# A change to a kernel

A Trainium2 kernel in raw Bass. Each change is traced through the code before it is run; then its result is given, and at the end why.

## The inputs

From the reference program:

~~~python
D_MODEL = 1024
BATCH = 1
SEQ = 1024
DEPTH = 2
DEC_BATCH = 8
DEC_SEQ = 4
PAST_LEN = 4096
PAGE_SIZE = 128
N_MIXERS = 2
N_ATTN_LAYERS = (DEPTH + 1) // 2
N_MLSTM_LAYERS = DEPTH // 2
N_META = 16
EPS = 1e-6
ATT_HEADS = 16
ATT_KV_HEADS = 4
ATT_GROUP = ATT_HEADS // ATT_KV_HEADS
ATT_HEAD_DIM = D_MODEL // ATT_HEADS
WINDOW = 128
ATT_BLOCK = 128
NUM_BUCKETS = 32
MAX_DISTANCE = 128
ML_HEADS = 4
ML_DK = (D_MODEL // 2) // ML_HEADS
ML_DV = D_MODEL // ML_HEADS
ML_CHUNK = 64
GATE_SOFTCAP = 15.0
D_FF = 4 * D_MODEL
kernel_name = "hybrid_swa_sink_mlstm_decoder_step"
~~~

The reference program's inputs, by name, type and shape:

~~~text
x_prompt: float32 [1, 1024, 1024]
x_sample: float32 [8, 4, 1024]
cache_k: float32 [1, 8, 128, 4, 64]
cache_v: float32 [1, 8, 128, 4, 64]
state_C: float32 [1, 8, 4, 128, 256]
state_n: float32 [1, 8, 4, 128]
state_m: float32 [1, 8, 4]
meta_tokens: float32 [16, 1024]
rel_table: float32 [32, 16]
norm_mix: float32 [2, 1024]
norm_mlp: float32 [2, 1024]
attn_w_qkv: float32 [1, 1024, 1536]
attn_q_norm: float32 [1, 64]
attn_k_norm: float32 [1, 64]
attn_sinks: float32 [1, 16]
attn_w_o: float32 [1, 1024, 1024]
mlstm_w_in: float32 [1, 1024, 3072]
mlstm_w_gate: float32 [1, 1024, 8]
mlstm_b_gate: float32 [1, 8]
mlstm_out_norm: float32 [1, 1024]
mlstm_w_out: float32 [1, 1024, 1024]
mlp_w_up: float32 [2, 1024, 4096]
mlp_w_down: float32 [2, 4096, 1024]
~~~

## The kernel

This version passes the check below. Parts that the changes do not touch are left out, as marked.

~~~python
from contextlib import ExitStack
import numpy as np
import concourse.bass as bass
from concourse import mybir
F32 = mybir.dt.float32
F32R = mybir.dt.float32r
ACT = mybir.ActivationFunctionType
ALU = mybir.AluOpType
AX = mybir.AxisListType.X
P = 128
D = 1024
KC = D // P
SEQ, META, NB, NS = 1024, 16, 8, 4
SAMPLE = NB * NS
BLK = 128
NBLK = SEQ // BLK
# ... lines 17 to 20 left out
TP = 3 * TG
TG1 = COL_M // 3
TILES = NBLK + 1
LAST = SAMPLE + META
EPS = 1e-6
QH, KH, HD, WIN = 16, 4, 64, 128
# ... lines 27 to 83 left out
def shape_constants():
# ... lines 85 to 93 left out
    own = (js // NS == ts // NS) & (js <= ts)
    c["own_causal"] = np.where(own, 0.0, NEG).astype(np.float32)
# ... lines 96 to 122 left out
def build(nc, a, out, scratch):
    with ExitStack() as ctx:
# ... lines 125 to 130 left out
        WLO = WHI + 16384
# ... lines 132 to 172 left out
        v_tok = at("v_tok", R0 + 8608, [P, TILES, KH * HD])
        bias = at("bias", R0 + 8608 + 9216, [P, QH, 2 * BLK])
        v_meta = at("v_meta", R0 + 8608 + 9216 + 16384, [META, KH * HD])
# ... lines 176 to 191 left out
        ps = ctx.enter_context(nc.psum_tensor("ps", [P, 8, 512], F32))
# ... lines 193 to 197 left out
        def rstd1(rows=slice(0, P)):
# ... lines 199 to 258 left out
        def chunk_mms(slot, k, kc, cols, bank, hi, lo, k_of, start, stop, w=TG):
            wh = w_hi[:, slot, :].rearrange("p (k n) -> p k n", k=kc)[:, k, cols]
            wl = w_lo[:, slot, :].rearrange("p (k n) -> p k n", k=kc)[:, k, cols]
# ... lines 262 to 271 left out
        def w_block(w, slot, k, kc, cols):
            return w[:, slot, :].rearrange("p (k n) -> p k n", k=kc)[:, k, cols]
        def pass_hi(slot, k, kc, cols, bank, hi, start, width):
            for i, w in enumerate((w_hi, w_lo)):
                for g in range(3):
                    c = slice(g * width, group_end(g, width))
                    nc.tensor.matmul(ps[:, bank + g, 0:c.stop - c.start], w_block(w, slot, k, kc, cols),
                                     hi[:, k, c], start=start and i == 0, stop=False)
        def pass_lo(slot, k, kc, cols, bank, lo, stop, width):
            for g in range(3):
                c = slice(g * width, group_end(g, width))
                last = nc.tensor.matmul(ps[:, bank + g, 0:c.stop - c.start], w_block(w_hi, slot, k, kc, cols),
# ... lines 284 to 400 left out
        for half in range(2):
            small += [(qk_gain[HD * half:HD * half + HD, 0:1], a["attn_q_norm"].rearrange("a d -> d a")),
                      (qk_gain[HD * half:HD * half + HD, 1:2], a["attn_k_norm"].rearrange("a d -> d a"))]
# ... lines 404 to 427 left out
        def turn_x_pe(pe, c):
            x_tile_wait(pe, c)
            n = x_rows(c)
            for half in range(2):
                if c in turn_free:
                    taken, count = turn_free[c][half]
                    pe.wait_ge(taken, count)
                for f in range(4):
                    last = nc.tensor.transpose(ps[:, turn_banks[c][half], f * P:f * P + n],
                                               tok(c)[:, (4 * half + f) * P:(4 * half + f + 1) * P], ident[0:n, 0:n])
                last.then_inc(xt_ready, 1)
        def take_x(eng, c, half):
            n = x_rows(c)
            eng.wait_ge(xt_ready, 2 * c + half + 1)
            src = ps[:, turn_banks[c][half], :].rearrange("p (f n) -> p f n", f=4)[:, :, 0:n]
            return x[:, 4 * half:4 * half + 4, c * P:c * P + n], src
# ... lines 444 to 661 left out
        def v_edge_pool(pool, half):
            if half:
# ... lines 664 to 732 left out
        def qkv_side_dve(dve, u, groups=range(3)):
            for g in groups:
# ... lines 735 to 741 left out
                else:
# ... lines 743 to 747 left out
                    nc.vector.tensor_copy(
                        v_tok[0:n, 4 * g:4 * g + tiles, u * P:(u + 1) * P],
# ... lines 750 to 755 left out
        def qkv_dve(dve):
            for u in range(2, 12):
# ... lines 758 to 769 left out
                if u == V_UNITS + 1:
                    dve.wait_ge(v_taken, 3)
                    nc.vector.tensor_copy(v_meta[:, 0:P], v_tok[SAMPLE:LAST, 0, 0:P]).then_inc(vmeta_done, 1)
# ... lines 773 to 787 left out
        def turns_dve(dve, n):
            src = ps[:, 6 + n % 2, 2 * BLK:4 * BLK]
            if V_TURNS <= n < CACHE_TURNS:
                t0 = 2 * (n - V_TURNS)
                nr, tiles = (P, 2) if t0 + 2 <= NBLK else (HD, 1)
                nc.vector.tensor_copy(v_tok[0:nr, t0:t0 + tiles, P:2 * P],
# ... lines 794 to 799 left out
        def last_meta_dve(dve):
            dve.wait_ge(v_taken, V_TAKEN)
            nc.vector.tensor_copy(v_meta[:, P:2 * P], v_tok[SAMPLE:LAST, 0, P:2 * P]).then_inc(vmeta_done, 1)
        def v_cross(sp, gp):
# ... lines 804 to 808 left out
            sp.dma_start(v_nat[0:HD, gp, :, :], v_tok[HD:P, 0:NBLK, gp * P:gp * P + HD]).then_inc(att_in, 16)
            sp.dma_start(v_nat[HD:P, gp, :, :], v_tok[0:HD, 1:NBLK + 1, gp * P + HD:gp * P + P]).then_inc(att_in, 16)
        def caches_v(sp):
# ... lines 812 to 816 left out
            sp.dma_start(last_v[0:HD, :], v_tok[HD:P, NBLK - 1, :]).then_inc(kv_out, 16)
            sp.dma_start(last_v[HD:BLK, :], v_tok[0:HD, NBLK, :]).then_inc(kv_out, 16)
            for b in range(NB):
                sp.dma_start(out[5][0, b, WIN - NS:WIN].rearrange("s h d -> s (h d)"),
                               v_tok[NS * b:NS * b + NS, 0, :]).then_inc(kv_out, 16)
# ... lines 822 to 838 left out
        def head_of(step, k):
            return 8 * (step // 2) + 4 * (k % 2) + 2 * (step % 2) + k // 2
# ... lines 841 to 856 left out
        NG = 4 * TILES
        P_BUFS = 4
        LAG, READY = 4, 2
        SPREAD_AT, BUILD_AT = NG // 2, NG // 2 + 4
# ... lines 861 to 866 left out
        v_nat = at("v_nat", WLO + 4096 * (10 % 4), [P, 2, NBLK, HD])
# ... lines 868 to 876 left out
        t_done, pT_ready, pv_done = sem("t_done"), sem("pT_ready"), sem("pv_done")
        o_hi_done, o_taken, vmeta_done = sem("o_hi_done"), sem("o_taken"), sem("vmeta_done")
# ... lines 879 to 891 left out
                return prob[p_buf(n)][0:META, 0:4 * META].rearrange("p (k s) -> p k s", k=4)
            return prob_all(n)[:, :].rearrange("p (k s) -> p k s", k=4)
        def probT_of(n):
            return probT[n % 3][:, :]
        def sink_at(step, k):
            return 4 * step + 2 * (k % 2) + k // 2
        def main_at(k):
            return HD * (k % 2)
        def edge_at(k):
            return BLK * (1 - k % 2)
        def scores_of(n, k):
            return ps[:, 2 * (n % 2) + k % 2, 2 * BLK * (k // 2):2 * BLK * (k // 2) + SEEN]
        def bias_of(n, step, k):
            h = head_of(step, k)
            if n % TILES == 0:
                return bias[0:META, h, BLK:BLK + META]
            return bias[:, h, 0:SEEN] if k % 2 else bias[:, h, HD:HD + SEEN]
        def block_of(n):
            step, b = divmod(n, TILES)
            return (COL_M, META, step, b) if b == 0 else (BLK * (b - 1), BLK, step, b)
        def unseen_pool(pool):
            pool.wait_ge(line_out, 16)
            nc.gpsimd.memset(unseen[:, :], NEG).then_inc(pool_made, 1)
        def att_block_scores_pe(n):
            qc, nq, step, b = block_of(n)
            gp, ip = divmod(step, 2)
            for i in range(2):
                for half, par, to, kc, w in ((0, 1, 0, -BLK, SEEN), (1, 0, 0, -HD, SEEN), (1, 1, HD, -HD, BLK),
                                             (0, 0, 0, -HD, BLK), (1, 1, 0, HD, HD), (0, 0, BLK, -BLK, HD)):
                    rows, qs = slice(HD * par, HD * par + HD), slice(HD * half, HD * half + HD)
                    last = nc.tensor.matmul(scores_of(n, 2 * i + par)[qs, to:to + w],
                                            q[rows, 4 * gp + 2 * ip + i, qc:qc + BLK][:, qs],
                                            kn[rows, gp, qc + kc:qc + kc + w], start=True, stop=True)
            return last
        def att_scores_pe(pe, n):
            qc, nq, step, b = block_of(n)
            gp, ip = divmod(step, 2)
            if n == 1:
                pe.wait_ge(pool_made, 4)
            if n >= 2:
                pe.wait_ge(s_taken, n - 1)
            if b >= 2:
                att_block_scores_pe(n).then_inc(s_done, 1)
                return
            for k in range(4):
                rows = slice(HD * (k % 2), HD * (k % 2) + HD)
                lhsT = q[rows, 4 * gp + 2 * ip + k // 2, qc:qc + nq]
                if b == 0:
                    last = nc.tensor.matmul(scores_of(n, k)[0:nq, 0:nq], lhsT, kn[rows, gp, qc:qc + nq],
                                            start=True, stop=True)
                    continue
                o = scores_of(n, k)[:, main_at(k):main_at(k) + BLK]
                if b == 1:
                    nc.tensor.matmul(o[:, 0:HD - META], ones[rows, :], unseen[rows, 0:HD - META], start=True, stop=True)
                    nc.tensor.matmul(o[:, HD - META:HD], lhsT, kn[rows, gp, COL_M:COL_M + META], start=True, stop=True)
                    nc.tensor.matmul(o[:, HD:BLK], lhsT, kn[rows, gp, qc:qc + HD], start=True, stop=True)
            if b:
                for half, kc in enumerate((qc - BLK, qc + HD)):
                    for k in range(4):
                        rows = slice(HD * (k % 2), HD * (k % 2) + HD)
                        qs = slice(HD * half, HD * half + HD)
                        o = scores_of(n, k)[qs, edge_at(k):edge_at(k) + HD]
                        if kc < 0:
                            nc.tensor.matmul(o, ones[rows, qs], unseen[rows, :], start=True, stop=True)
                        else:
                            last = nc.tensor.matmul(o, q[rows, 4 * gp + 2 * ip + k // 2, qc:qc + BLK][:, qs],
                                                    kn[rows, gp, kc:kc + HD], start=True, stop=True)
            last.then_inc(s_done, 1)
        def att_transpose_pe(pe, n):
            qc, nq, step, b = block_of(n)
            pe.wait_ge(prob_ready, n + 1)
            if n >= 1:
                pe.wait_ge(pT_ready, n)
            for k in range(4):
                pr = prob_of(n, k)
                if b:
                    pr = pr[:, main_at(k):main_at(k) + BLK]
                last = nc.tensor.transpose(ps[0:nq, 4, BLK * k:BLK * k + nq], pr, ident[0:nq, 0:nq])
            if b:
                for i in range(2):
# ... lines 972 to 978 stand in the diff
                pe.wait_ge(o_taken, n - 1)
            turns_pe(pe, n)
            if n == 0:
                pe.wait_ge(vmeta_done, 1)
            if n == 2 * TILES:
                pe.wait_ge(v_taken, V_TAKEN)
                pe.wait_ge(vmeta_done, 2)
# ... lines 986 to 994 stand in the diff
                if b == 0:
                    last = nc.tensor.matmul(o[rows, :, 0:nq], v_meta[:, cols], own[0:nq, par:4:2, 0:nq],
# ... lines 997 to 1014 stand in the diff
                att_scores_pe(pe, 0)
            elif i == 1:
                qkv_side_pe(pe, V_LAST - 1, 0)
            elif i == 2:
                att_scores_pe(pe, 1)
                qkv_side_pe(pe, V_LAST - 1, 1)
            else:
                qkv_side_pe(pe, V_LAST - 1, 2)
        def att_pe(pe):
            for n in range(2, NG + 6, 2):
                if 6 <= n < NG + LAG:
                    att_transpose_pe(pe, n - 4)
                if n == NG:
                    turn_k_pe(pe, 0)
                    turn_k_pe(pe, 1)
                if n == NG + 2:
                    sample_scores_pe(pe)
                if n < NG:
                    if n == 3 * TILES - 1:
                        pe.wait_ge(qk_normed, 30)
                    att_scores_pe(pe, n)
                    att_scores_pe(pe, n + 1)
                if n == 2:
                    pe.wait_ge(qk_ln, 30)
                    pe.wait_ge(out_free, V_LAST + 1)
                    att_transpose_pe(pe, 0)
# ... lines 1041 to 1050 stand in the diff
        def att_softmax_dve(dve, n):
            qc, nq, step, b = block_of(n)
            b3 = p_buf(n)
            st = stat[0:nq, b3, :, :]
            dve.wait_ge(s_done, n + 1)
            if n >= P_BUFS:
                dve.wait_ge(t_done, n - P_BUFS + 1)
            if n == 3:
                dve.wait_ge(out_free, V_LAST + 1)
            if n == P_BUFS:
                dve.wait_ge(qk_sum, 30)
            w = SEEN if b else META
            for k in range(4):
                last = nc.vector.tensor_tensor_reduce(
                    out=prob_of(n, k), in0=scores_of(n, k)[0:nq, 0:w], in1=bias_of(n, step, k), scale=-1.0,
                    scalar=nsinks[0:nq, sink_at(step, k):sink_at(step, k) + 1], op0=ALU.add, op1=ALU.min,
                    accum_out=st[:, 1, k:k + 1])
            last.then_inc(s_taken, 1)
        def att_logit_pool(pool, n):
            qc, nq, step, b = block_of(n)
            st = stat[0:nq, p_buf(n), :, :]
            pool.wait_ge(s_taken, n + 1)
            logit, least = (st[:, j, :].rearrange("p (i a) -> p i a", i=2) for j in (2, 1))
            nc.gpsimd.tensor_tensor(logit, sinks[0:nq, 4 * step:4 * step + 4].rearrange("p (a i) -> p i a", a=2), least, ALU.add
                                    ).then_inc(logit_done, 1)
        def att_exp_act(act, n):
            qc, nq, step, b = block_of(n)
            b3 = p_buf(n)
            st = stat[0:nq, b3, :, :]
            act.wait_ge(s_taken, n + 1)
            for k in range(4):
                pr = prob_of(n, k)
                nc.scalar.activation(pr, pr, ACT.Exp, scale=-1.0, bias=st[:, 1, k:k + 1],
                                     accum_out=st[:, 3, k:k + 1])
            act.wait_ge(logit_done, n + 1)
            nc.scalar.activation(esink[0:nq, b3, :], st[:, 2, :], ACT.Exp).then_inc(exp_done, 1)
        def att_den_pool(pool, n):
            nq = block_of(n)[1]
            b3 = p_buf(n)
            st = stat[0:nq, b3, :, :]
            pool.wait_ge(exp_done, n + 1)
            nc.gpsimd.tensor_tensor(st[:, 3, :], st[:, 3, :], esink[0:nq, b3, :], ALU.add).then_inc(den_done, 1)
        def att_den_dve(dve, n):
            nq = block_of(n)[1]
            st = stat[0:nq, p_buf(n), :, :]
            dve.wait_ge(den_done, n + 1)
            nc.vector.reciprocal(st[:, 4, :], st[:, 3, :]).then_inc(rden_done, 1)
        def att_scale_pool(pool, n):
            qc, nq, step, b = block_of(n)
            b3 = p_buf(n)
            pool.wait_ge(rden_done, n + 1)
            pr = probs_of(n)
            w = SEEN if b else META
            nc.gpsimd.tensor_tensor(pr, pr, stat[0:nq, b3, 4, :].unsqueeze(2).to_broadcast([nq, 4, w]),
                                    ALU.mult).then_inc(prob_ready, 1)
        def att_pT_act(act, n):
            qc, nq, step, b = block_of(n)
            act.wait_ge(t_done, n + 1)
            if n >= 3:
                act.wait_ge(pv_done, n - 2)
            if b:
                src, dst = ps[:, 4:6, :].rearrange("p b s -> p (b s)")[:, 0:6 * BLK], probT_of(n)
            else:
                src = ps[0:nq, 4, :].rearrange("p (k s) -> p k s", k=4)[:, :, 0:nq]
                dst = probT_of(n)[0:nq, 0:4 * BLK].rearrange("p (k s) -> p k s", k=4)[:, :, 0:nq]
            nc.scalar.activation(dst, src, ACT.Copy).then_inc(pT_ready, 1)
        def o_views(n):
            qc, nq, step, b = block_of(n)
            gp, ip = divmod(step, 2)
            c = 4 * gp + 2 * ip
            src = ps[:, 6 + n % 2, 0:2 * BLK].rearrange("p (i s) -> p i s", i=2)[:, :, 0:nq]
            return src, o_hi[:, c:c + 2, qc:qc + nq], o_lo[:, c:c + 2, qc:qc + nq]
        def att_o_dve(dve, n):
            src, hi, lo = o_views(n)
            dve.wait_ge(pv_done, n + 1)
            nc.vector.tensor_copy(hi, src).then_inc(o_hi_done, 1)
            turns_dve(dve, n)
            dve.wait_ge(o_hi_done, n + 1)
            nc.vector.tensor_tensor(lo, src, hi.bitcast(F32), ALU.subtract).then_inc(o_taken, 1)
        def att_first_act(act):
# ... lines 1131 to 1135 left out
        def att_act(act):
            for n in range(READY + 1, NG + LAG):
                if n in (3, 4):
                    att_pT_act(act, n - 3)
                if n >= LAG + 2:
                    att_pT_act(act, n - LAG)
                if n <= NG:
                    att_exp_act(act, n - 1)
                if n == NG + 1:
# ... lines 1145 to 1155 left out
        def att_dve(dve):
            for n in range(2, NG + 6, 2):
# ... lines 1158 to 1161 left out
                if n < NG:
                    att_softmax_dve(dve, n)
                if n == NG:
                    turn_k_dve(dve, 0)
                    turn_k_dve(dve, 1)
                if READY < n <= NG:
                    att_den_dve(dve, n - 1)
                if n < NG:
# ... lines 1170 to 1172 left out
                if n == NG:
                    turn_k_dve(dve, 2)
                if n < NG:
                    att_den_dve(dve, n)
                if n == CACHE_TURNS + LAG + 1:
# ... lines 1178 to 1192 left out
        small += [(s_sink[64 * half:64 * half + 64, 0:1],
                   bass.AP(a["attn_sinks"].tensor, 0, [[1, QH], [0, NS], [1, 1]])) for half in range(2)]
# ... lines 1195 to 1199 left out
        def sample_loads(sp):
# ... lines 1201 to 1204 left out
            for half in range(2):
                sp.dma_start(s_bias[64 * half:64 * half + 64, :],
                               line_src(BLK - 1, [[BLK * LINE, QH], [LINE - 1, NS], [1, WIN + NS]])
                               ).then_inc(kc_in, 16)
        def spread_dve(dve):
# ... lines 1210 to 1214 left out
            for gp in range(2):
                for par in range(2):
                    g = 2 * gp + par
                    rows = slice(HD * par, HD * par + HD)
# ... lines 1219 to 1221 left out
        def turn_k_pe(pe, j):
            if j == 0:
                pe.wait_ge(kc_in, 64)
                pe.wait_ge(s_taken, NG - 1)
# ... lines 1226 to 1252 left out
        def sample_scores_pe(pe):
            pe.wait_ge(s_taken, NG)
            pe.wait_ge(k_copied, 4)
            pe.wait_ge(q_spread, 5)
            for t in range(4):
                for c, ncol, keys in ((0, WIN, lambda gp, b: kcT[:, gp, b, :]),
                                      (WIN, SAMPLE, lambda gp, b: kn[:, gp, COL_S:COL_M])):
                    for gp in range(2):
                        for half in range(2):
                            b = 2 * t + half
                            c0 = 256 * (t % 2) + c
                            o = ps[64 * half:64 * half + 64, 2 + t // 2, c0:c0 + ncol]
# ... lines 1265 to 1307 left out
        def sample_values_pe(pe):
            pe.wait_ge(sp_copied, 2)
            own = pnT[:, :, :].rearrange("p t (h r) -> p t h r", h=2)
            for gp in range(2):
                cols = slice(P * gp, P * gp + P)
                nc.tensor.matmul(ps[:, 6, 256 * gp:256 * gp + 256], v_tok[0:SAMPLE, 0, cols],
                                 own[:, :, :, 32 * gp:32 * gp + 32], start=True, stop=False)
                for b in range(NB):
                    r = 64 * (b % 2) + 32 * gp
                    last = nc.tensor.matmul(ps[:, 6, 256 * gp + 32 * b:256 * gp + 32 * b + 32], v_c[:, b, cols],
                                            pcT[:, b // 2, r:r + 32], start=False, stop=b == NB - 1)
            last.then_inc(s_turns, 1)
        def sample_o(gp, par):
            rows = slice(HD * par, HD * par + HD)
# ... lines 1322 to 1324 left out
            return src[:, :, par], hi, lo
# ... lines 1326 to 1341 left out
        def reload_x(sp):
            sp.wait_ge(s_taken, NG)
# ... lines 1344 to 1358 left out
        def wo_pe(pe):
            pe.wait_ge(w_lo_ready, U_WO + 1)
            pe.wait_ge(o_taken, NG - TILES + 4)
            group_pe(pe, U_WO, N_WO, 0, o_hi, o_lo, TG)
            pe.wait_ge(o_taken, NG - TILES + 7)
            group_pe(pe, U_WO, N_WO, 1, o_hi, o_lo, TG)
            pe.wait_ge(o_taken, NG)
# ... lines 1366 to 1395 left out
        def since(name, layer, count):
            return count + (SHARED.get(name, NG) + layer * PER_LAYER[name])
# ... lines 1398 to 1468 left out
        def mlp_sp(sp, layer, u0):
# ... lines 1470 to 1483 left out
            for half in range(2):
                slot = (r + 2 + half) % 2
                sp.dma_start(raw_k4[:, slot, :, :], down[:, 4 * i:4 * i + 4, 512 * half:512 * half + 512]
# ... lines 1487 to 1660 left out
        def mlp_act(act, layer, u0, n0, prefetch, norm=None):
# ... lines 1662 to 1672 left out
            for j in range(4):
                if j == 0:
# ... lines 1675 to 1677 left out
                    continue
# ... lines 1679 to 1873 left out
        def downs_pe(pe, layer, u0, n0, turns, units):
            _, w, _ = mlp_cols(layer)
            ups = 4 * layer
            for j in range(4, units):
                pe.wait_ge(w_lo_ready, u0 + j + 1)
                slot = (u0 + j) % 4
                for c in range(2):
# ... lines 1881 to 1885 left out
                    cols, bank = slice(P * c, P * c + P), out_banks(n0 + o)
                    early = 3 if o == 0 else 4
                    for k in range(early):
                        if o == 0:
                            pe.wait_ge(act_split, ups + k + 1)
                        pass_hi(slot, k, 4, cols, bank, act_hi, k == 0, w)
                        if turns:
                            turns(4 + o, k)
                    for k in range(early):
                        last = pass_lo(slot, k, 4, cols, bank, act_lo, k == 3, w)
                        if turns:
                            turns(4 + o, 4 + k)
                    for k in range(early, 4):
                        pe.wait_ge(act_split, ups + k + 1)
                        pass_hi(slot, k, 4, cols, bank, act_hi, False, w)
                        last = pass_lo(slot, k, 4, cols, bank, act_lo, True, w)
# ... lines 1902 to 1990 left out
        SK_STEP, SK_OUT, SK_HI, SK_LO = NG, 16, 1, 8
# ... lines 1992 to 2036 left out
        def gates_dve2(dve):
            step = [1]
            def do(ins):
                step[0] += 1
                ins.then_inc(gate_dve, 1)
                dve.wait_ge(gate_dve, step[0])
# ... lines 2043 to 2073 left out
            return step[0]
# ... lines 2075 to 2099 left out
        def s_loads(sp):
            sp.wait_ge(rows_out, 64)
            sp.wait_ge(out_ready, N_IN + 1)
            cols = [[TP, MH], [1, SAMPLE], [1, 1]]
            sp.dma_start(sc[:, 0:1], line_src(2 * MH * TP + COL_S, cols), allow_slow_non_contiguous=True
                         ).then_inc(s_in, 16)
            sp.dma_start(sc[:, 1:2], line_src(3 * MH * TP + COL_S, cols), allow_slow_non_contiguous=True
# ... lines 2107 to 2271 left out
        def og_load(sp):
            sp.wait_ge(out_ready, N_OUT)
            sp.wait_ge(og_out, 16 * (KC - 1))
            for i, cols in enumerate(OG_PARTS):
                sp.dma_start(og[:, 0:KC - 1, cols], scratch["og"][:, 0:KC - 1, cols]).then_inc(og_in[i], 16)
# ... lines 2277 to 2282 left out
        def hview(bank, n, rows=P):
# ... lines 2284 to 2367 left out
        def qs_pool(pool, c):
# ... lines 2369 to 2373 left out
            qc = qk[:, 0:MH, BLK * (c - 1):BLK * c]
            nc.gpsimd.tensor_tensor(qc, qc, w, ALU.mult).then_inc(qs_ready, 1)
# ... lines 2376 to 2582 left out
        def s_turn_pe(pe):
            pe.wait_ge(s_y, 1)
            for half in range(2):
                last = nc.tensor.transpose(ps[:, 6, P * half:P * half + P], y_s[:, P * half:P * half + P], ident)
# ... lines 2587 to 2856 left out
        def y_store_pair(sp, g, cols):
            if g < 4:
                t = 2 * g
                sp.dma_start(out[0][0, t * P:t * P + 2 * P, cols].rearrange("(t p) d -> p t d", p=P),
                             y_st[:, t:t + 2, cols]).then_inc(y_out, 16)
            else:
                sp.dma_start(out[1].rearrange("b s d -> (b s) d")[:, cols], y_st[0:SAMPLE, NBLK, cols]
# ... lines 2864 to 2939 left out
        def _(pool):
# ... lines 2941 to 2947 left out
            for n in range(NG + 1):
                if n:
                    att_den_pool(pool, n - 1)
                if n < NG:
# ... lines 2952 to 3057 left out
~~~

## The check

Each version is built for the chip and then run in the instruction-level simulator with its race detector on. The run must end, and the outputs must be finite and agree with the reference within bounds. A version can fail by a data race, a semaphore race, a deadlock, NaN or inf, wrong values, a read of memory that it has not written, or a refusal by the build. The simulator fills memory that was never written with NaN and refuses most reads of bytes that still belong to an earlier tile.

## Change 1, to the kernel above

~~~diff
--- before.py
+++ after.py
@@ -972,7 +972,7 @@
                     e = 2 * SEEN * i + BLK
                     last = nc.tensor.transpose(ps[:, 5, BLK * i:BLK * i + BLK], prob_all(n)[:, e:e + BLK], ident)
             last.then_inc(t_done, 1)
-        def att_values_pe(pe, n):
+        def att_values_ready_pe(pe, n):
             qc, nq, step, b = block_of(n)
             gp, ip = divmod(step, 2)
             if n >= 2:
@@ -986,9 +986,12 @@
             pe.wait_ge(pT_ready, n + 1)
             if n in (1, 2 * TILES + 1):
                 pe.wait_ge(att_in, 16 * 16 + (32 if n == 1 else 64))
-            o = ps[:, 6 + n % 2, 0:2 * BLK].rearrange("p (i s) -> p i s", i=2)
-            own = probT_of(n)[:, 0:4 * BLK].rearrange("p (k s) -> p k s", k=4)
-            edge = probT_of(n)[:, 4 * BLK:6 * BLK].rearrange("p (i s) -> p i s", i=2)
+        def outs_of(n):
+            return ps[:, 6 + n % 2, 0:2 * BLK].rearrange("p (i s) -> p i s", i=2)
+        def att_own_values_pe(n):
+            qc, nq, step, b = block_of(n)
+            gp = step // 2
+            o, own = outs_of(n), probT_of(n)[:, 0:4 * BLK].rearrange("p (k s) -> p k s", k=4)
             for par in range(2):
                 rows = slice(HD * par, HD * par + HD)
                 cols = slice((2 * gp + par) * HD, (2 * gp + par) * HD + HD)
@@ -997,18 +1000,32 @@
                                             start=True, stop=True)
                 else:
                     nc.tensor.matmul(o[rows, :, :], v_tok[:, b - 1, cols], own[:, par:4:2, :], start=True, stop=False)
-            if b:
-                for half in range(1 if b == 1 else 0, 2):
-                    for par in range(2):
-                        rows = slice(HD * par, HD * par + HD)
-                        cols = slice((2 * gp + par) * HD, (2 * gp + par) * HD + HD)
-                        qs = slice(HD * half, HD * half + HD)
-                        if half == 0:
-                            v = v_nat[rows, gp, b - 2, :] if par == 0 else v_tok[rows, b - 2, cols]
-                        else:
-                            v = v_tok[rows, b, cols] if par == 0 else v_nat[rows, gp, b - 1, :]
-                        last = nc.tensor.matmul(o[rows, :, qs], v, edge[rows, :, qs], start=False, stop=half == 1)
+            if b == 0:
+                last.then_inc(pv_done, 1)
+        def att_edge_values_pe(n):
+            qc, nq, step, b = block_of(n)
+            gp = step // 2
+            o, edge = outs_of(n), probT_of(n)[:, 4 * BLK:6 * BLK].rearrange("p (i s) -> p i s", i=2)
+            if b == 0:
+                return
+            for half in range(1 if b == 1 else 0, 2):
+                for par in range(2):
+                    rows = slice(HD * par, HD * par + HD)
+                    cols = slice((2 * gp + par) * HD, (2 * gp + par) * HD + HD)
+                    qs = slice(HD * half, HD * half + HD)
+                    if half == 0:
+                        v = v_nat[rows, gp, b - 2, :] if par == 0 else v_tok[rows, b - 2, cols]
+                    else:
+                        v = v_tok[rows, b, cols] if par == 0 else v_nat[rows, gp, b - 1, :]
+                    last = nc.tensor.matmul(o[rows, :, qs], v, edge[rows, :, qs], start=False, stop=half == 1)
             last.then_inc(pv_done, 1)
+        def att_pair_values_pe(pe, rounds):
+            for n in rounds:
+                att_values_ready_pe(pe, n)
+            for n in rounds:
+                att_own_values_pe(n)
+            for n in rounds:
+                att_edge_values_pe(n)
         def att_first_pe(pe, i):
             if i == 0:
                 pe.wait_ge(out_free, V_LAST)
@@ -1041,10 +1058,8 @@
                     att_transpose_pe(pe, 1)
                 if 6 <= n < NG + LAG:
                     att_transpose_pe(pe, n - 3)
-                if n >= 6:
-                    att_values_pe(pe, n - 5)
-                if 4 <= n < NG + LAG:
-                    att_values_pe(pe, n - 4)
+                if n >= 4:
+                    att_pair_values_pe(pe, [j for j in (n - 5, n - 4) if 0 <= j < NG])
                 if n == NG:
                     turn_k_pe(pe, 2)
                     turn_k_pe(pe, 3)
~~~

### Trace

1. The hunks in diff order.
 - Hunk 1 renames `att_values_pe` to `att_values_ready_pe`. It keeps the waits (`o_taken`, `vmeta_done`, `v_taken`, `pT_ready`, `att_in`) and `turns_pe`.
 - Hunk 2 adds `outs_of` (PSUM bank 6 + n % 2, columns 0:256) and `att_own_values_pe` (reads `probT_of(n)`, `v_tok`, `v_meta`).
 - Hunk 3 gives `pv_done` an increment in the own part when b == 0, moves the edge matmuls into `att_edge_values_pe` with its own `pv_done` increment, and adds `att_pair_values_pe`: ready for all rounds, then own for all, then edge for all.
 - Hunk 4 replaces the two calls for n - 5 and n - 4 in `att_pe` by one pair call.

2. Do the rounds still cover 0 to 35 once each? TILES is NBLK + 1 = 9 and NG = 36, so n runs 2, 4, ..., 40. At n = 4 the list is [0], since -1 is filtered; the old code also did only 0. At n = 6 it is [1, 2]; at n = 22, [17, 18]; at n = 38, [33, 34]; at n = 40, [35], because 36 fails `0 <= j < NG`. The old guards gave the same set.

3. Are the new names and operands sound? In the own part, `last` is bound only under b == 0 and used only under b == 0. In the edge part, b == 0 returns before `last` is needed, and half 1 always runs otherwise. `gp = step // 2` equals the old divmod result. Operands, slices and start/stop flags are the old ones, so no operand rule changes.

4. Does interleaving two rounds harm accumulation? The Trainium skill's PSUM page says a matmul with `first_mm` clears the written bits of the whole 2 KiB bank over the quadrants it writes. In pair (n - 5, n - 4), n is even, so n - 5 is odd and uses bank 7 while n - 4 uses bank 6. The order is own into 7, own into 6, edge into 7, edge into 6. No start=True in bank 6 clears bits of bank 7. If `turns_pe` writes the columns 256:512 that `turns_dve` reads, it does so in its own round's bank before that round's own part, as before; its body is left out. Accumulation holds.

5. Can moving the n - 4 waits ahead of the n - 5 matmuls close a cycle? `o_taken` for round n - 4 needs n - 5 increments, meaning rounds 0 to n - 6. For 18 that is 17, so round 16, whose values were issued in pair (15, 16). `pT_ready` for 18 needs 19, and `att_transpose_pe(pe, 19)` at n = 22 already waited `pT_ready` 19. `att_pT_act` of 18 needs `pv_done` 16, that of 19 needs 17; both come from rounds up to 16. These waits close.

6. Round 18 is also `n == 2 * TILES`, with `pe.wait_ge(v_taken, V_TAKEN)` and `pe.wait_ge(vmeta_done, 2)`. Those waits now stand before round 17's matmuls. If `last_meta_dve` came after `att_o_dve(17)` on the Vector queue, this would hang. Its place and the value of CACHE_TURNS are in lines left out, so nothing printed shows that cycle.

7. Is probT still held long enough in the ordinary case? `probT[n % 3]` gives three buffers. Rounds 17, 18 and 19 use 2, 0 and 1. The writer of round n waits `pv_done` n - 2, meant to say that rounds 0 to n - 3 have finished. That meaning rests on `pv_done` rising in round order.

8. Does `pv_done` rise in round order? For an ordinary pair such as (1, 2), both have b > 0, so the edge parts increment 1 then 2. Now the b == 0 rounds: 0, 9, 18, 27.
 - Round 0 is alone at n = 4.
 - Round 9 is first in pair (9, 10) at n = 14: own(9) increments to 10, edge(9) returns, edge(10) increments to 11. Order kept.
 - Round 27 is first in (27, 28): same.
 - Round 18 is second in pair (17, 18) at n = 22. Round 17 has step 1, b = 8, so it has an edge part.

9. Pair (17, 18) by hand. Rounds 0 to 16 leave `pv_done` at 17. The PE queue then holds:
 - own(17): two matmuls into bank 7, start=True, stop=False, no increment;
 - own(18): two matmuls into bank 6 from `v_meta`, and `if b == 0: last.then_inc(pv_done, 1)`, so `pv_done` becomes 18;
 - edge(17): four matmuls into bank 7, the last incrementing to 19;
 - edge(18): returns.

 The increment to 18 thus fires when own(18) completes, before any edge(17) matmul has finished.

10. Who waits for 18? `att_o_dve(dve, 17)` does `dve.wait_ge(pv_done, n + 1)`, which is 18, then `nc.vector.tensor_copy(hi, src)` with src = bank 7, columns 0:256, all partitions. It is released by round 18's increment. The four edge matmuls `o[rows, :, qs]` write those same bank 7 columns. Is there another wait on the Vector side? `o_hi_done` is the Vector engine's own semaphore and follows the copy; `pv_done` is the only printed link from PE to this read. PE's program order does not order Vector's read after later matmuls. So the copy in `att_o_dve(17)` and edge(17) touch the same PSUM bank with nothing between them. The Trainium skill's PSUM page calls a PE write beside a Vector read of one bank and quadrant a collision that the hardware neither arbitrates nor stalls.

11. A second victim: `att_pT_act(act, 20)` waits `pv_done` 18 and writes `probT[2]`, the buffer edge(17) reads. The same early increment releases it, though `t_done` for round 20 comes from a transpose issued at n = 24, after edge(17) in the PE queue, and matmuls complete in program order there. That second access is therefore ordered by `t_done`; only the PSUM read is exposed.

12. Is this better called a semaphore race? All `pv_done` increments shown come from PE in program order, and MATMULs complete in order by the skill's TensorE page, so the 18th is always own(18)'s. The wait is met by one definite increment, just the wrong one. Round 18's own reader waits 19, which is edge(17)'s increment, after own(18), so it is safe.

13. Weighing. The count, flag and bank checks hold, and the possible hang at round 18's moved waits rests on unseen lines. The swapped `pv_done` increments at pair (17, 18) leave the Vector read of bank 7 unordered with edge(17)'s writes on every schedule. Half-summed outputs could follow, but the race detector should meet the unordered accesses first. The forecast is a data race on PSUM bank 7.

Verdict before the run: it fails with a data race (chance of passing: 4 in 100).

### Result

The version failed with a data race.

~~~text
PsumBankConflict: PSUM bank conflict (core 0): DVE READ(ps) and the earlier PE WRITE(ps) both use PSUM bank 7, partitions 0-31, and nothing orders them: the earlier instruction is PE instruction #1522 and engine DVE is only synchronized with PE instructions through #1519.
Prior Instruction I-8160 :  PE Matmult out=[dt.float32@ps_set+3648:[[4096, 64], [128, 2], [1, 64]]] in=[dt.float32@probT2_111_set+576:[[768, 64], [128, 2], [1, 64]], dt.float32@v_tok_84_set+2048:[[2304, 64], [1, 64]]] start_tensor_calc=False stop_tensor_calc=True tile_size=(64, 64) tile_position=(0, 0) 
Current Instruction I-4149 : DVE TensorCopy wait:S[pv_done]>=18 out=[dt.float32r@o_hi_118_set+3044:[[8592, 128], [1074, 2], [1, 128]]] in=[dt.float32@ps_set+3584:[[4096, 128], [1, 256]]]  update:S[o_hi_done]++1
~~~

## Trying a fix

Steps 9 and 10 found it: PE #1522 is edge(17), half 1, par 0 on bank 7; DVE's `pv_done` >= 18 reaches only #1519, own(18). A b == 0 round's matmuls must keep their place among the edge parts, so increments follow rounds.

~~~diff
--- before.py
+++ after.py
@@ -1024,6 +1024,9 @@
                 att_values_ready_pe(pe, n)
             for n in rounds:
-                att_own_values_pe(n)
+                if block_of(n)[3]:
+                    att_own_values_pe(n)
             for n in rounds:
+                if block_of(n)[3] == 0:
+                    att_own_values_pe(n)
                 att_edge_values_pe(n)
         def att_first_pe(pe, i):
~~~

Pair (17, 18) now runs own(17), edge(17) to 18, own(18) to 19. Pairs (9, 10) and (27, 28) issue the second round's own part first, in the other bank, and still count in order; round 0 is alone. Since #1522 ran behind round 18's hoisted waits, step 6's hang did not occur. Rounds after 18 remain untested, and left-out lines could hide a later fault, but their printed waits and counts hold. Chance of passing: 90 in 100.

The patched version passed the check.

The run confirms that with round order restored the whole decoder step ends race-free and within bounds, rounds after 18 included; the patched version was not run on a chip. It cures the fault and keeps the pairing. It gives up the change's phase order in one pair, where own(18) follows edge(17). In pairs (9, 10) and (27, 28) both own parts still come before the edge part, and only the two own parts change places. No further place to mend shows.

## Why change 1 failed

The rule that decides, from the code: `att_o_dve` and `att_pT_act` read `pv_done` as a count of finished rounds, so it must rise in round order. Before the change `att_values_pe` issued a round's own and edge matmuls together, which kept that order. The Trainium skill's PSUM page says colliding readers mostly get wrong data, and the copy could also take an unfinished sum, so a chip could give wrong values (chip: not run).

The trace in hindsight. Steps 9 and 10 decided it and hold: the swapped increments in pair (17, 18) and the Vector copy of bank 7 that they release.

Step 10's "the only printed link from PE to this read" leaned on left-out lines. `att_softmax_dve` also waits on PE through `s_done`, and the calls of `att_o_dve` are not printed. The message settles it: Vector is synchronized only through #1519.

To carry over. When per-round work is split into phases over a pair of rounds and a counting semaphore marks rounds done, list the increments in issue order for every kind of round, especially a special round second in the pair. Check that count n + 1 still means round n has finished.
